# Wider split-precision matmuls for the attention and convolution projections: 512-column products, new bank assignment and a two-engine evacuation

A Trainium2 kernel in raw Bass, reviewed for correctness before it was run.

## The reference

~~~python
import math
import jax, jax.numpy as jnp
from jax import lax
import numpy as np
D_MODEL = 1024
BATCH = 1
SEQ = 256
DEPTH = 1
N_Q_HEADS = 8
N_KV_HEADS = 4
GQA_GROUP = N_Q_HEADS // N_KV_HEADS
HEAD_DIM = 128
WINDOW = 128
BLOCK = 128
N_HALO = -(-WINDOW // BLOCK)
NEG_INF = -1e30
CONV_CH = D_MODEL
CONV_WIDTH = 31
CONV_PAD = (CONV_WIDTH - 1) // 2
CONV_IN_W = 2 * CONV_CH
Q_W = N_Q_HEADS * HEAD_DIM
KV_W = N_KV_HEADS * HEAD_DIM
GATE_W = 2 * D_MODEL
Q_OFF = CONV_IN_W
K_OFF = Q_OFF + Q_W
V_OFF = K_OFF + KV_W
G_OFF = V_OFF + KV_W
IN_WIDTH = G_OFF + GATE_W
N_GROUPS = 4
EXPERTS_PER_GROUP = 8
N_EXPERTS = N_GROUPS * EXPERTS_PER_GROUP
TOP_K = 2
EXPERT_HIDDEN = D_MODEL // 4
LN_EPS = 1e-5
DEEPNORM_ALPHA = (2.0 * DEPTH) ** 0.25
DEEPNORM_BETA = (8.0 * DEPTH) ** -0.25
kernel_name = "hybrid_conv_swa_hmoe_encoder"
def layer_norm(x, g, b):
    xf = x.astype(jnp.float32)
    mu = xf.mean(-1, keepdims=True)
    var = jnp.square(xf - mu).mean(-1, keepdims=True)
    return ((xf - mu) * lax.rsqrt(var + LN_EPS) * g + b).astype(x.dtype)
def conformer_conv(u, w_dw, b_dw, ln_g, ln_b, w_proj):
    a, gate = jnp.split(u, 2, axis=-1)
    h = a * jax.nn.sigmoid(gate)
    h = lax.conv_general_dilated(
        h, w_dw[:, None, :].astype(h.dtype), window_strides=(1,),
        padding=((CONV_PAD, CONV_PAD),),
        dimension_numbers=("NWC", "WIO", "NWC"),
        feature_group_count=CONV_CH) + b_dw
    h = jax.nn.silu(layer_norm(h, ln_g, ln_b))
    return h @ w_proj
def windowed_gqa(q, k, v, sink, slopes):
    B, S = q.shape[0], q.shape[1]
    nb = S // BLOCK
    span = (2 * N_HALO + 1) * BLOCK
    qb = q.reshape(B, nb, BLOCK, N_KV_HEADS, GQA_GROUP, HEAD_DIM)
    def band(t):
        tp = jnp.pad(t, ((0, 0), (N_HALO * BLOCK, N_HALO * BLOCK), (0, 0), (0, 0)))
        tp = tp.reshape(B, nb + 2 * N_HALO, BLOCK, N_KV_HEADS, HEAD_DIM)
        return jnp.concatenate([tp[:, o:o + nb] for o in range(2 * N_HALO + 1)], axis=2)
    kb, vb = band(k), band(v)
    s = jnp.einsum("bnqhgd,bnshd->bnhgqs", qb, kb,
                   preferred_element_type=jnp.float32) * (HEAD_DIM ** -0.5)
    qi = jnp.arange(BLOCK)[:, None]
    kj = jnp.arange(span)[None, :]
    rel = kj - N_HALO * BLOCK - qi
    kpos = jnp.arange(nb)[:, None, None] * BLOCK - N_HALO * BLOCK + kj
    valid = (jnp.abs(rel) <= WINDOW)[None] & (kpos >= 0) & (kpos < S)
    dist = jnp.abs(rel).astype(jnp.float32)
    alibi = -slopes.reshape(N_KV_HEADS, GQA_GROUP)[:, :, None, None] * dist
    s = jnp.where(valid[None, :, None, None], s + alibi, NEG_INF)
    sk = sink.astype(jnp.float32).reshape(N_KV_HEADS, GQA_GROUP)[:, :, None, None]
    m = jnp.maximum(s.max(-1, keepdims=True), sk)
    p = jnp.exp(s - m)
    p = p / (p.sum(-1, keepdims=True) + jnp.exp(sk - m))
    o = jnp.einsum("bnhgqs,bnshd->bnqhgd", p.astype(v.dtype), vb)
    return o.reshape(B, S, Q_W).astype(q.dtype)
def hierarchical_moe(x, w_rg, b_rg, w_re, b_re, w_gate_up, w_down):
    B, S, D = x.shape
    t = x.reshape(B * S, D)
    g_logits = (t @ w_rg + b_rg).astype(jnp.float32)
    g_prob = jax.nn.softmax(g_logits, axis=-1)
    g_idx = jnp.argmax(g_logits, axis=-1)
    g_w = jnp.take_along_axis(g_prob, g_idx[:, None], axis=-1)
    e_logits = (t @ w_re + b_re).astype(jnp.float32).reshape(-1, N_GROUPS, EXPERTS_PER_GROUP)
    e_in = jnp.take_along_axis(e_logits, g_idx[:, None, None], axis=1)[:, 0]
    e_prob = jax.nn.softmax(e_in, axis=-1)
    top_w, top_i = lax.top_k(e_prob, TOP_K)
    top_w = top_w / top_w.sum(-1, keepdims=True)
    expert_id = g_idx[:, None] * EXPERTS_PER_GROUP + top_i
    weight = g_w * top_w
    comb = (jax.nn.one_hot(expert_id, N_EXPERTS, dtype=jnp.float32) * weight[..., None]).sum(1)
    out = jnp.zeros((B * S, D), jnp.float32)
    for e in range(N_EXPERTS):
        hg, hu = jnp.split(t @ w_gate_up[e], 2, axis=-1)
        out = out + comb[:, e:e + 1] * ((jax.nn.silu(hg) * hu) @ w_down[e])
    return out.astype(x.dtype).reshape(B, S, D)
def setup_inputs(seed: int = 0) -> dict:
    key = jax.random.key(seed)
    ks = jax.random.split(key, 24)
    L, D = DEPTH, D_MODEL
    f32 = jnp.float32
    def nrm(k, shape, scale):
        return jax.random.normal(k, shape, f32) * scale
    x = nrm(ks[0], (BATCH, SEQ, D), 1.0)
    w_in = nrm(ks[1], (L, D, IN_WIDTH), D ** -0.5)
    w_in = w_in.at[:, :, V_OFF:V_OFF + KV_W].multiply(DEEPNORM_BETA)
    return {
        "x": x,
        "w_in": w_in,
        "b_gate": nrm(ks[2], (L, GATE_W), 0.02),
        "w_dw": nrm(ks[3], (L, CONV_WIDTH, CONV_CH), CONV_WIDTH ** -0.5),
        "b_dw": nrm(ks[4], (L, CONV_CH), 0.02),
        "conv_ln_g": 1.0 + nrm(ks[5], (L, CONV_CH), 0.02),
        "conv_ln_b": nrm(ks[6], (L, CONV_CH), 0.02),
        "w_conv_proj": nrm(ks[7], (L, CONV_CH, D), CONV_CH ** -0.5),
        "attn_sink": nrm(ks[8], (L, N_Q_HEADS), 0.5),
        "w_attn_proj": nrm(ks[9], (L, Q_W, D), Q_W ** -0.5),
        "w_out": nrm(ks[10], (L, D, D), D ** -0.5 * DEEPNORM_BETA),
        "ln1_g": 1.0 + nrm(ks[11], (L, D), 0.02),
        "ln1_b": nrm(ks[12], (L, D), 0.02),
        "w_router_group": nrm(ks[13], (L, D, N_GROUPS), D ** -0.5),
        "b_router_group": nrm(ks[14], (L, N_GROUPS), 0.01),
        "w_router_expert": nrm(ks[15], (L, D, N_EXPERTS), D ** -0.5),
        "b_router_expert": nrm(ks[16], (L, N_EXPERTS), 0.01),
        "w_gate_up": nrm(ks[17], (L, N_EXPERTS, D, 2 * EXPERT_HIDDEN), D ** -0.5),
        "w_down": nrm(ks[18], (L, N_EXPERTS, EXPERT_HIDDEN, D), EXPERT_HIDDEN ** -0.5 * DEEPNORM_BETA),
        "ln2_g": 1.0 + nrm(ks[19], (L, D), 0.02),
        "ln2_b": nrm(ks[20], (L, D), 0.02),
    }
def reference(x, w_in, b_gate, w_dw, b_dw, conv_ln_g, conv_ln_b, w_conv_proj, attn_sink,
              w_attn_proj, w_out, ln1_g, ln1_b, w_router_group, b_router_group,
              w_router_expert, b_router_expert, w_gate_up, w_down, ln2_g, ln2_b):
    B, S, _ = x.shape
    slopes = jnp.exp2(-8.0 * jnp.arange(1, N_Q_HEADS + 1, dtype=jnp.float32) / N_Q_HEADS)
    for l in range(DEPTH):
        proj = x @ w_in[l]
        conv_u = proj[..., :Q_OFF]
        q = proj[..., Q_OFF:K_OFF].reshape(B, S, N_Q_HEADS, HEAD_DIM)
        k = proj[..., K_OFF:V_OFF].reshape(B, S, N_KV_HEADS, HEAD_DIM)
        v = proj[..., V_OFF:G_OFF].reshape(B, S, N_KV_HEADS, HEAD_DIM)
        gates = jax.nn.sigmoid(proj[..., G_OFF:] + b_gate[l])
        g_conv, g_attn = gates[..., :D_MODEL], gates[..., D_MODEL:]
        conv_out = conformer_conv(conv_u, w_dw[l], b_dw[l], conv_ln_g[l], conv_ln_b[l], w_conv_proj[l])
        attn_out = windowed_gqa(q, k, v, attn_sink[l], slopes) @ w_attn_proj[l]
        mixed = (g_conv * conv_out + g_attn * attn_out) @ w_out[l]
        x = layer_norm(DEEPNORM_ALPHA * x + mixed, ln1_g[l], ln1_b[l])
        moe = hierarchical_moe(x, w_router_group[l], b_router_group[l], w_router_expert[l],
                               b_router_expert[l], w_gate_up[l], w_down[l])
        x = layer_norm(DEEPNORM_ALPHA * x + moe, ln2_g[l], ln2_b[l])
    return x
_drawn_inputs = setup_inputs
def setup_inputs(seed=0):
    import zlib
    import numpy as np
    out = dict(_drawn_inputs(seed))
    spreads = {}
    factors = {'b_gate': 8.0,
     'b_dw': 7.782,
     'conv_ln_g': 8.0,
     'conv_ln_b': 8.0,
     'attn_sink': 42.046,
     'b_router_group': 5.963,
     'b_router_expert': 17.347,
     'ln2_g': 8.122,
     'ln2_b': 8.38}
    for name, (base, spread) in spreads.items():
        noise = np.random.default_rng([zlib.crc32(name.encode()), seed]).standard_normal(out[name].shape)
        drawn = base * np.exp(spread * noise) if base else spread * noise
        out[name] = __import__('jax').numpy.asarray(drawn.astype(out[name].dtype))
    for name, factor in factors.items():
        out[name] = (out[name] * factor).astype(out[name].dtype)
    return out
~~~

## The kernel before

This version passed the check below.

Parts that the change does not touch are left out, as marked.

~~~python
from contextlib import ExitStack
import concourse.bass as bass
import numpy as np
from concourse import mybir
F32 = mybir.dt.float32
F32R = mybir.dt.float32r
I32 = mybir.dt.int32
ALU = mybir.AluOpType
ACT = mybir.ActivationFunctionType
X_AXIS = mybir.AxisListType.X
P = 128
D = 1024
SEQ = 256
HEADS, KV_HEADS = 8, 4
CONV_WIDTH = 31
PAD = (CONV_WIDTH - 1) // 2
WINDOW = 128
GROUPS, PER_GROUP = 4, 8
EXPERTS = GROUPS * PER_GROUP
HIDDEN = D // 4
LN_EPS = 1e-5
ALPHA = 2.0 ** 0.25
SCALE = float(P) ** -0.5
FAR = 3e32
NEVER = 1e30
NO_LOGIT = -8e30
KT = D // P
TT = SEQ // P
HT = HIDDEN // P
LOGITS = GROUPS + EXPERTS
HALF_ROWS = P // 2
NEEDLES = 8
HALF = 512
ORDER = [c for i in range(KT) for c in (i, KT + i)]
ORDER += list(range(16, 32)) + list(range(40, 48)) + list(range(32, 40))
N_IN = len(ORDER)
B_ATTN, B_CONV, B_OUT = N_IN, N_IN + KT, N_IN + 2 * KT
N_BLOCKS = N_IN + 3 * KT
Q_BLOCK, V_BLOCK, GATE_BLOCK = 16, 28, 32
WARM_START, WARM_ROUTE, WARM_PLACE = 3, 7, 1
RAW = 4
SPLIT = 2
PSUM_PAIRS = 3
DVE_TAPS = KT * CONV_WIDTH
# ... lines 45 to 52 left out
B_MEAN, B_VAR = 44, B_ATTN
B_SILU = 52
B_NORM = 36
OVER_FREE = 61
NATIVE = (0, 1)
def split_block(n):
    return [b for b in range(N_BLOCKS) if b not in NATIVE][n]
def splits_before(b):
    return b - sum(n < b for n in NATIVE)
WIN = 64
PAIRS = EXPERTS // 2
WINDOWS = SEQ // WIN
ROUTED = 2 * SEQ
SLOTS = 4
GU_N = KT * 2 * HIDDEN
GU_HALF = GU_N // 2
WD_N = HT * D
SLOT_N = GU_N + WD_N
EXTRA, GU_HOMES = SLOTS, SLOTS + 2
LATE, FIRST, WD_HOMES = SLOTS, SLOTS + 2, SLOTS + 4
RING = 3
# ... lines 74 to 83 left out
C_IDENT, C_TRI, C_IOTA = 0, P, 2 * P
C_RANK4 = C_IOTA + ROUTED
C_TOKEN = C_RANK4 + GROUPS
C_END = C_TOKEN + TT
A_BGATE = 0
A_WDW = 16
A_BDW = A_WDW + KT * CONV_WIDTH
A_LNG = A_BDW + KT
A_LNB = A_LNG + KT
A_LN1 = A_LNB + KT
A_END = A_LN1 + 2 * KT
R_BIAS, R_SINK, R_END = 0, LOGITS, LOGITS + HEADS
# ... lines 96 to 107 left out
def encoder_kernel(nc, first, x, consts, dists, chan, rows, w_in, w_attn, w_conv, w_out, ln1, ln2, w_router,
                   w_gate_up, w_down, out):
    with ExitStack() as ctx:
        def sb(name, shape, dt=F32):
            return ctx.enter_context(nc.sbuf_tensor(name, shape, dt))
        def sem(name):
            return ctx.enter_context(nc.semaphore(name))
# ... lines 115 to 117 left out
        par = sb("par", [P, A_END])
        row = sb("row", [P, R_END])
        xt = sb("xt", [P, TT, D])
        raw = sb("raw", [P, RAW, D])
        gates = sb("gates", [P, 18, SEQ])
        kT_at = nc.sbuf_base
        kT = sb("kT", [P, KV_HEADS, SEQ])
        pT_at = nc.sbuf_base
        pT = sb("pT", [P, 2, TT, SEQ])
        sig_at = nc.sbuf_base
        sig = sb("sig", [P, 2, SEQ])
        wr_sb = sb("wr", [P, KT * LOGITS + HALF_ROWS // 2])
        wr = wr_sb[:, 0:KT * LOGITS].rearrange("p (k n) -> p k n", k=KT)
        x_at = nc.sbuf_base
        x_hi, x_lo = sb("x_hi", [P, KT, SEQ], F32R), sb("x_lo", [P, KT, SEQ], F32R)
        a_at = nc.sbuf_base
        a_hi, a_lo = sb("a_hi", [P, KT, SEQ], F32R), sb("a_lo", [P, KT, SEQ], F32R)
        w_hi = sb("w_hi", [P, SPLIT, D], F32R)
        w_lo_at = nc.sbuf_base
        w_lo = sb("w_lo", [P, SPLIT, D], F32R)
        ones = sb("ones", [P, P])
        mean_ones = sb("mean_ones", [P, P])
        eps = sb("eps", [P, 1])
        small = sb("small", [P, 8, 2 * HEADS])
        stat = sb("stat", [P, TT, 2, 6])
        mv = sb("mv", [P, TT, 5])
        rt = sb("rt", [P, 10, TT, EXPERTS])
        rs = sb("rs", [P, 16, TT])
        rg = sb("rg", [P, 3, TT, GROUPS])
        info_sb = sb("info", [P, 2, TT, 6], F32R)
        load_f = sb("load_f", [1, 1])
        load_i = sb("load_i", [1, 1], I32)
# ... lines 150 to 168 left out
        native_w = packed[:, :, SEQ:]
        ln_rows = raw[:, 2:4, :]
        ln2_rows = slots[:, 2, 0:2 * D].rearrange("p (a n) -> p a n", a=2)
        rt_flat = rt[:].rearrange("p a t e -> p (a t e)")
        bias_wr = rt_flat[:, 0:KT * LOGITS].rearrange("p (k n) -> p k n", k=KT)
        wr_sums = rt_flat[:, KT * LOGITS:(KT + 2) * LOGITS].rearrange("p (a n) -> p a n", a=2)
        masked = rt[:, 1:3, :, :].rearrange("p a t e -> p (a t e)")[:, 0:TT * (EXPERTS + NEEDLES)].rearrange(
            "p (t n) -> p t n", t=TT)
        parts = [kT[:, 0, i * P:(i + 1) * P] for i in range(TT)]
        both_halves = kT[:, 1, 64:64 + LOGITS]
        needles = rt[:, 3, 0, 0:TT * NEEDLES].rearrange("p (t n) -> p t n", t=TT)
        x1T = raw[:, 0:2, :].rearrange("p a (b t) -> p (a b) t", t=SEQ)
        x1_hi = x_hi[:].rearrange("p i t -> p (i t)").rearrange("p (t n) -> p t n", t=TT)
        x1_lo = x_lo[:].rearrange("p i t -> p (i t)").rearrange("p (t n) -> p t n", t=TT)
        compact = w_hi[:, 1, :].rearrange("p (t n) -> p t n", t=TT)
        xgT = gates[:].rearrange("p a t -> p (a t)").rearrange("p (k n) -> p k n", k=KT)
        y_hi, y_lo = w_hi[:, 0, :], w_lo[:, 0, :]
        first_places = w_hi[:, 0, 0:2 * SEQ].rearrange("p (t n) -> p t n", t=TT)
        spare_sb = nc.alloc_sbuf_tensor_at("spare", [P, 2, GU_HALF], F32, offset=a_at)
        late_sb = nc.alloc_sbuf_tensor_at("late", [P, 2, GU_HALF], F32, offset=x_at)
        weight_sb = nc.alloc_sbuf_tensor_at("weights", [P, 2, TT, EXPERTS], F32R, offset=sig_at + 4 * SEQ)
        sums_sb = nc.alloc_sbuf_tensor_at("sums", [P, 2, P], F32R, offset=kT_at + 4 * 2 * SEQ)
        onehot_sb = nc.alloc_sbuf_tensor_at("onehot", [P, TT, EXPERTS], F32R, offset=kT_at + 4 * 3 * SEQ)
        gat_sb = nc.alloc_sbuf_tensor_at("gat", [P, 2, TT, P], F32R, offset=pT_at)
        def gu_home(e, c):
            h = gu_home_of(e)
# ... lines 195 to 227 left out
        bank = [ctx.enter_context(nc.psum_tensor(f"bank{i}", [P, HALF], F32)) for i in range(8)]
# ... lines 229 to 258 left out
        x_hi_done, x_lo_done = sem("x_hi_done"), sem("x_lo_done")
        w_hi_done, w_lo_done = sem("w_hi_done"), sem("w_lo_done")
        block_done = sem("block_done")
        sigmoid_done, glu_done = sem("sigmoid_done"), sem("glu_done")
        qkv_copied, gates_done = sem("qkv_copied"), sem("gates_done")
        half_done, taps_done = sem("half_done"), sem("taps_done")
        denominators_done = sem("denominators_done")
        scores_done, scores_read = sem("scores_done"), sem("scores_read")
        neg_max_done, exp_done, sink_in, sink_exp = (
            sem(n) for n in ("neg_max_done", "exp_done", "sink_in", "sink_exp"))
        prob_ready, p_turned, p_copied = sem("prob_ready"), sem("p_turned"), sem("p_copied")
        pv_done, o_hi_done, o_lo_done = sem("pv_done"), sem("o_hi_done"), sem("o_lo_done")
        attn_gated, conv_gated, merged = sem("attn_gated"), sem("conv_gated"), sem("merged")
        m_hi_done, m_lo_done = sem("m_hi_done"), sem("m_lo_done")
        mean_done, centered, squared, var_done = (sem(n) for n in ("mean_done", "centered", "squared", "var_done"))
        summed, squares_summed = sem("summed"), sem("squares_summed")
        std_done, scaled, silu_done, c_lo_done = (sem(n) for n in ("std_done", "scaled", "silu_done", "c_lo_done"))
        dve_step = sem("dve_step")
        ln_var, ln_std, z_shift, x1_hi_done, x1_lo_done = (
            sem(n) for n in ("ln_var", "ln_std", "z_shift", "x1_hi_done", "x1_lo_done"))
        wr_summed, wr_means_done, wr_ready, sums_ready = (
            sem(n) for n in ("wr_summed", "wr_means_done", "wr_ready", "sums_ready"))
        out_done, r_copied, z_done, x1_set = (sem(n) for n in ("out_done", "r_copied", "z_done", "x1_set"))
        r_turned, rT_by_act, rT_by_dve, logits_done = (
            sem(n) for n in ("r_turned", "rT_by_act", "rT_by_dve", "logits_done"))
        parts_done, parts_copied = sem("parts_done"), sem("parts_copied")
# ... lines 285 to 316 left out
        def gu_bank(p):
            return bank[6] if is_pair(p, 1) else bank[0]
        def block_of(b):
            if b < B_ATTN:
                return w_in[ORDER[b]]
            if b < B_CONV:
                return w_attn[b - B_ATTN]
            if b < B_OUT:
                return w_conv[b - B_CONV]
            return w_out[(b - B_OUT) * P:(b - B_OUT + 1) * P, :]
        def raw_of(b):
            return (b - len(NATIVE)) % RAW
        def raw_loads(b):
            return (b - len(NATIVE)) // RAW + (2 if raw_of(b) == 0 else 1)
        def wait_pair_read(eng, q):
            if q < Q_BLOCK // 2:
                eng.wait_ge(glu_done, q + 1)
            elif q < GATE_BLOCK // 2:
                eng.wait_ge(qkv_copied, q - Q_BLOCK // 2 + 1)
            elif q < N_IN // 2:
                eng.wait_ge(gates_done, q - GATE_BLOCK // 2 + 1)
            elif q < B_CONV // 2:
                eng.wait_ge(attn_gated, q - N_IN // 2 + 1)
            else:
                eng.wait_ge(conv_gated, q - B_CONV // 2 + 1)
        block = ctx.enter_context(nc.Block())
        @block.sync
        def _(sp):
# ... lines 345 to 359 left out
            for b in range(3, N_BLOCKS):
                if b >= 2 + RAW:
                    sp.wait_ge(w_lo_done, 2 * splits_before(b - RAW) + 2)
                sp.dma_start(raw[:, raw_of(b), :], block_of(b)).then_inc(raw_loaded[raw_of(b)], 16)
                if b == 5:
# ... lines 365 to 381 left out
                if b == OVER_FREE:
                    sp.wait_ge(silu_done, KT)
                    sp.wait_ge(c_lo_done, KT)
                    sp.wait_ge(pv_done, HEADS)
                if OVER_FREE <= b < OVER_FREE + 8 and (b - OVER_FREE) % 2 == 0:
# ... lines 387 to 391 left out
            load_down(1)
            sp.wait_ge(w_lo_done, 2 * splits_before(N_BLOCKS))
            sp.dma_start(ln_rows, ln1.broadcast_to([P, 2, D])).then_inc(s_ln1, 16)
            sp.wait_ge(out_done, 2 * TT)
            load_gate_up(5)
            def refill(p):
                for c in range(2):
                    sp.wait_ge(gu_done if c else gu_half_done, p - RING + 1)
                    for e in (2 * p, 2 * p + 1):
                        load_half(e, c)
# ... lines 402 to 435 left out
        def _(pool):
# ... lines 437 to 442 left out
            def split_lo(b):
                n = splits_before(b)
                for h in range(2):
                    m = slice(h * HALF, (h + 1) * HALF)
                    pool.wait_ge(w_hi_done, 2 * n + h + 1)
                    nc.gpsimd.tensor_tensor(w_lo[:, n % SPLIT, m], raw[:, raw_of(b), m],
                                            w_hi[:, n % SPLIT, m].bitcast(F32), ALU.subtract).then_inc(w_lo_done, 1)
            for b in range(N_BLOCKS):
                if b not in NATIVE:
# ... lines 452 to 464 left out
            for t in range(TT):
                pool.wait_ge(x1_set, t + 1)
                nc.gpsimd.tensor_tensor(xt[:, t, :], xt[:, t, :], ln_rows[:, 1, :], ALU.add).then_inc(x1_set, 1)
            pool.wait_ge(down_done, 2)
            nc.gpsimd.memset(xgT[:, :, ROUTED:], 0.0).then_inc(pads_set, 1)
# ... lines 470 to 491 left out
            pool.wait_ge(scaled_z, 1)
            nc.gpsimd.tensor_tensor(first_half, first_half, ln2_rows[:, 1, 0:HALF], ALU.add).then_inc(result_by_pool, 1)
        @block.scalar
        def _(act):
            def split_hi(b, halves=(0, 1)):
                n = splits_before(b)
                for h in halves:
# ... lines 499 to 503 left out
                    if n >= SPLIT and h == 0:
                        act.wait_ge(half_done, n - SPLIT + 1)
                    elif n >= SPLIT:
                        act.wait_ge(block_done, split_block(n - SPLIT) + 1)
                    nc.scalar.copy(w_hi[:, n % SPLIT, m], raw[:, raw_of(b), m]).then_inc(w_hi_done, 1)
            def evacuate(q):
                src = pair_bank[q % PSUM_PAIRS]
                act.wait_ge(block_done, 2 * q + 2)
                if q < Q_BLOCK // 2:
                    if q >= 2:
                        act.wait_ge(glu_done, q - 1)
                    nc.scalar.activation(sig[:, q % 2, :], src[:, SEQ:], ACT.Sigmoid).then_inc(sigmoid_done, 1)
                elif V_BLOCK // 2 <= q < GATE_BLOCK // 2:
                    act.wait_ge(block_done, GATE_BLOCK)
                    nc.scalar.copy(v_sb[:, q - V_BLOCK // 2, :], src[:]).then_inc(qkv_copied, 1)
                elif q < GATE_BLOCK // 2:
                    n = 2 * (q - Q_BLOCK // 2)
                    dst = qT[:, n:n + 2, :] if n < HEADS else kT[:, n - 8:n - 6, :]
                    nc.scalar.copy(dst, src[:].rearrange("p (a t) -> p a t", a=2)).then_inc(qkv_copied, 1)
                elif q < N_IN // 2:
                    if q == GATE_BLOCK // 2:
                        act.wait_ge(s_par, 16)
                        act.wait_ge(x_lo_done, KT)
                    for j in range(2):
                        c = ORDER[2 * q + j] - GATE_BLOCK
                        ins = nc.scalar.activation(gates[:, c, :], src[:, j * SEQ:(j + 1) * SEQ], ACT.Sigmoid,
                                                   bias=par[:, A_BGATE + c:A_BGATE + c + 1])
                    ins.then_inc(gates_done, 1)
                elif q >= B_CONV // 2:
                    m = q - B_CONV // 2
                    act.wait_ge(merged, m + 1)
                    nc.scalar.copy(a_hi[:, 2 * m:2 * m + 2, :], gates[:, 2 * m:2 * m + 2, :]).then_inc(m_hi_done, 1)
            def exponentials(h):
                act.wait_ge(neg_max_done, h // 2 + 1)
                for t in range(TT):
                    ins = nc.scalar.activation(prob[:, h, t, :], prob[:, h, t, :], ACT.Exp, scale=SCALE,
                                               bias=small[:, 1, TT * h + t:TT * h + t + 1],
                                               accum_out=small[:, 2, TT * h + t:TT * h + t + 1])
                ins.then_inc(exp_done, 1)
            def normalize(h):
                for t in range(TT):
                    ins = nc.scalar.mul(prob[:, h, t, :], prob[:, h, t, :], small[:, 7, TT * h + t:TT * h + t + 1])
                ins.then_inc(prob_ready, 1)
            def copy_pT(h):
                act.wait_ge(p_turned, h + 1)
                if h >= 2:
                    act.wait_ge(pv_done, h - 1)
                nc.scalar.copy(pT[:, h % 2, :, :], t_bank[:].rearrange("p (a t) -> p a t", a=2)).then_inc(p_copied, 1)
            def split_o(h):
                act.wait_ge(pv_done, h + 1)
                nc.scalar.copy(a_hi[:, h, :], o_bank[h % 2][:, 0:SEQ]).then_inc(o_hi_done, 1)
            def conv_silu(tiles):
                act.wait_ge(x_lo_done, KT)
                act.wait_ge(block_done, N_IN)
                for i in tiles:
                    act.wait_ge(scaled, i // 2 + 1)
# ... lines 560 to 565 left out
            for k in range(KT):
                act.wait_ge(s_first[k], 16)
                nc.scalar.copy(x_hi[:, k, :], xT_raw[:, k, :]).then_inc(x_hi_done, 1)
                if k in (5, 7):
                    split_hi(2, ((k - 5) // 2,))
# ... lines 571 to 610 left out
            def copy_r(n, t, c):
                act.wait_ge(out_done, n + 1)
                nc.scalar.copy(xt[:, t, c * HALF:(c + 1) * HALF], out_bank[2 * t + c][:]).then_inc(r_copied, 1)
            def copy_rT(n, t, c):
                act.wait_ge(r_turned, n + 1)
# ... lines 616 to 621 left out
            def split_x1(t, c):
                m = slice(c * HALF, (c + 1) * HALF)
                nc.scalar.copy(x1_hi[:, t, m], xt[:, t, m]).then_inc(x1_hi_done, 1)
            nc.scalar.activation(sig[:, 0, 0:1], eps[:, 0:1], ACT.Sqrt)
            for n, (t, c) in enumerate(((0, 0), (1, 0), (0, 1), (1, 1))):
# ... lines 627 to 659 left out
            def copy_hT(p):
                act.wait_ge(h_turned, p + 1)
                if from_pair(p, 1):
                    act.wait_ge(down_done, 2 * p)
                nc.scalar.copy(hT, turn_bank[:, 0:HT * P].rearrange("p (k n) -> p k n", k=HT)).then_inc(hT_copied, 1)
            def split_y_hi(p):
                for c in range(2):
# ... lines 667 to 672 left out
            def copy_sorted():
                act.wait_ge(down_done, 2)
                act.wait_ge(x1_set, 2 * TT)
                for k in range(0, KT, 2):
# ... lines 677 to 679 left out
                    if k >= 4:
                        act.wait_ge(xgT_even, k // 2 + 1)
                        nc.scalar.mul(out_bank[k % 4][:], xt[:, k % 4 // 2, 0:HALF], ALPHA).then_inc(sums_by_act, 1)
            def pair(p, u):
                swish(p)
# ... lines 685 to 730 left out
        def _(dve):
# ... lines 732 to 765 left out
            def sum_tiles():
                while tiles_in[0] < KT and done[0] >= CONV_WIDTH * (tiles_in[0] + 2):
# ... lines 768 to 773 left out
                    if m == KT - 2:
                        nc.vector.tensor_tensor(sig[:], so_far, acc[:, m:m + 2, :], ALU.add).then_inc(summed, 1)
                    else:
                        chained(nc.vector.tensor_tensor(total_bank, so_far, acc[:, m:m + 2, :], ALU.add))
# ... lines 778 to 783 left out
            def sum_squares():
                for m in range(2, KT, 2):
                    dve.wait_ge(squared, m // 2 + 1)
                    so_far = square[:, 0:2, :] if m == 2 else square_bank
                    if m == KT - 2:
                        nc.vector.tensor_tensor(sig[:], so_far, square[:, m:m + 2, :],
                                                ALU.add).then_inc(squares_summed, 1)
                    else:
                        chained(nc.vector.tensor_tensor(square_bank, so_far, square[:, m:m + 2, :], ALU.add))
            def scale():
                dve.wait_ge(std_done, 1)
                chained(nc.vector.reciprocal(rstd_bank[:, 0:SEQ], sig[:, 0, :]))
                for m in range(0, KT, 2):
                    nc.vector.tensor_tensor(acc[:, m:m + 2, :], acc[:, m:m + 2, :],
                                            rstd_bank[:, 0:SEQ].unsqueeze(1).broadcast_to([P, 2, SEQ]),
                                            ALU.mult).then_inc(scaled, 1)
            def evacuate(q):
                src = pair_bank[q % PSUM_PAIRS]
                if q < Q_BLOCK // 2:
                    dve.wait_ge(sigmoid_done, q + 1)
                    nc.vector.tensor_tensor(h_pad[:, q, PAD:PAD + SEQ], src[:, 0:SEQ], sig[:, q % 2, :],
                                            ALU.mult).then_inc(glu_done, 1)
                    dve.wait_ge(glu_done, q + 1)
                elif N_IN // 2 <= q < B_CONV // 2:
                    m = q - N_IN // 2
                    dve.wait_ge(block_done, 2 * q + 2)
                    dve.wait_ge(gates_done, N_IN // 2 - GATE_BLOCK // 2)
                    g = gates[:, KT + 2 * m:KT + 2 * m + 2, :]
                    nc.vector.tensor_tensor(g, src[:].rearrange("p (a t) -> p a t", a=2), g,
                                            ALU.mult).then_inc(attn_gated, 1)
                elif q >= B_CONV // 2:
                    m = q - B_CONV // 2
                    g, other = gates[:, 2 * m:2 * m + 2, :], gates[:, KT + 2 * m:KT + 2 * m + 2, :]
                    dve.wait_ge(block_done, 2 * q + 2)
                    nc.vector.tensor_tensor(g, src[:].rearrange("p (a t) -> p a t", a=2), g,
                                            ALU.mult).then_inc(conv_gated, 1)
                    dve.wait_ge(conv_gated, m + 1)
                    dve.wait_ge(attn_gated, m + 1)
                    nc.vector.tensor_tensor(g, g, other, ALU.add).then_inc(merged, 1)
                    dve.wait_ge(m_hi_done, m + 1)
                    nc.vector.tensor_tensor(a_lo[:, 2 * m:2 * m + 2, :], g,
                                            a_hi[:, 2 * m:2 * m + 2, :].bitcast(F32),
                                            ALU.subtract).then_inc(m_lo_done, 1)
            def take_scores(h):
                dve.wait_ge(scores_done, h + 1)
                slope = 2.0 ** (-8.0 * (h + 1) / HEADS)
                nc.vector.scalar_tensor_tensor(prob[:, h, :, :].rearrange("p t n -> p (t n)"), dist, -slope / SCALE,
                                               score_bank[h % 2][:], ALU.mult, ALU.add).then_inc(scores_read, 1)
                if h % 2:
                    dve.wait_ge(scores_read, h + 1)
# ... lines 834 to 842 left out
            def sinks():
                dve.wait_ge(neg_max_done, HEADS // 2)
                nc.vector.tensor_tensor(small[:, 3, :].rearrange("p (h t) -> p h t", h=HEADS),
                                        small[:, 1, :].rearrange("p (h t) -> p h t", h=HEADS),
                                        row[:, R_SINK:R_SINK + HEADS].unsqueeze(2).broadcast_to([P, HEADS, TT]),
                                        ALU.add).then_inc(sink_in, 1)
            def denominators():
                dve.wait_ge(exp_done, HEADS)
# ... lines 851 to 853 left out
            def split_o(h):
                dve.wait_ge(o_hi_done, h + 1)
                nc.vector.tensor_tensor(a_lo[:, h, :], o_bank[h % 2][:, 0:SEQ], a_hi[:, h, :].bitcast(F32),
                                        ALU.subtract).then_inc(o_lo_done, 1)
            for k in range(KT):
                dve.wait_ge(x_hi_done, k + 1)
                nc.vector.tensor_tensor(x_lo[:, k, :], xT_raw[:, k, :], x_hi[:, k, :].bitcast(F32),
                                        ALU.subtract).then_inc(x_lo_done, 1)
            for b in range(N_BLOCKS):
# ... lines 863 to 897 left out
                if b == B_CONV - 2:
# ... lines 899 to 901 left out
                    nc.vector.tensor_tensor(row[:, R_BIAS:R_BIAS + LOGITS], row[:, R_BIAS:R_BIAS + LOGITS],
                                            wr_bank[:, 1, :], ALU.add).then_inc(wr_ready, 1)
                if b == B_OUT + 2:
                    nc.vector.memset(needles, NO_LOGIT)
# ... lines 906 to 918 left out
                if B_SILU < b <= B_SILU + KT // 2:
                    for i in range(2 * (b - B_SILU - 1), 2 * (b - B_SILU)):
                        dve.wait_ge(silu_done, i + 1)
                        nc.vector.tensor_tensor(x_lo[:, i, :], acc[:, i, :], x_hi[:, i, :].bitcast(F32),
                                                ALU.subtract).then_inc(c_lo_done, 1)
                if b in (B_OUT - 5, B_OUT - 3):
                    t = (b - B_OUT + 5) // 2
                    if t == 0:
                        dve.wait_ge(s_xt, 16)
                        dve.wait_ge(written, 1)
                    for c in range(2):
                        nc.vector.tensor_scalar(out_bank[2 * t + c][:], xt[:, t, c * HALF:(c + 1) * HALF], ALPHA, None,
# ... lines 931 to 984 left out
            chained(ins)
            nc.vector.tensor_scalar(onehot, marked[:, :, 0:EXPERTS], NEVER, None, ALU.is_equal).then_inc(onehot_done, 1)
            nc.vector.tensor_scalar(rs[:, 2, :], largest[:, :, 0], -1.0, None, ALU.mult)
            nc.vector.tensor_tensor(rg[:, 0, :, :], g_log, per_token(rs[:, 0, :], GROUPS),
# ... lines 989 to 1054 left out
            def copy_sorted():
                dve.wait_ge(down_done, 2)
                dve.wait_ge(x1_set, 2 * TT)
                for k in range(1, KT, 2):
                    dve.wait_ge(gathered, k + 1)
                    nc.vector.tensor_scalar(xgT[:, k, 0:ROUTED], out_bank[k % 4][:], ln1_gain(k), ln1_shift(k),
                                            ALU.mult, ALU.add).then_inc(xgT_odd, 1)
                    if k >= 4:
                        dve.wait_ge(xgT_odd, k // 2 + 1)
# ... lines 1064 to 1087 left out
            for t in range(TT):
                if t == 0:
                    chained(nc.vector.tensor_reduce(load_f[:], rt[0:1, 9, 0, :], X_AXIS, ALU.max))
                nc.vector.scalar_tensor_tensor(compact[:, t, :], iota, rs[:, 14, t:t + 1], first_choice[:, t, :],
                                               ALU.is_equal, ALU.add).then_inc(compact_built, 1)
            for w in range(WINDOWS + 1):
                nc.vector.tensor_scalar(starts_f[:, w, :], rt[0:1, 9, 1, :], float(WIN * w), float(ROUTED),
# ... lines 1095 to 1136 left out
            nc.vector.scalar_tensor_tensor(xt[:, 0, HALF:], r, mv[:, 0, 3:4], ln2_rows[:, 1, HALF:], ALU.mult,
                                           ALU.add).then_inc(result, 1)
        @block.tensor
        def _(pe):
            mm = nc.tensor.matmul
            def three_products(dst, pairs, first, last, **kw):
                (ah, al), (bh, bl) = pairs
                mm(dst, ah, bh, start=first, stop=False, **kw)
                mm(dst, ah, bl, start=False, stop=False, **kw)
                return mm(dst, al, bh, start=False, stop=last, **kw)
            def column_block(b, hi, lo, tile_ready=None):
                q = b // 2
                dst = pair_bank[q % PSUM_PAIRS][:, (b % 2) * SEQ:(b % 2 + 1) * SEQ]
                if b % 2 == 0 and q >= PSUM_PAIRS:
                    wait_pair_read(pe, q - PSUM_PAIRS)
                n = splits_before(b)
                for k in range(KT):
                    if k % 4 == 0:
                        pe.wait_ge(w_lo_done, 2 * n + k // 4 + 1)
                    if tile_ready is not None:
                        pe.wait_ge(tile_ready, k + 1)
                    w = slice(k * P, (k + 1) * P)
                    ins = three_products(dst, ((w_hi[:, n % SPLIT, w], w_lo[:, n % SPLIT, w]),
                                               (hi[:, k, :], lo[:, k, :])), k == 0, k == KT - 1)
                    if k == 3:
                        ins.then_inc(half_done, 1)
                ins.then_inc(block_done, 1)
            def native_blocks():
                for k in range(KT):
                    pe.wait_ge(s_first[k], 16)
                    for b in NATIVE:
                        ins = mm(pair_bank[0][:, b * SEQ:(b + 1) * SEQ], native_w[:, k, b * P:(b + 1) * P],
                                 xT_raw[:, k, :], start=(k == 0 and b == 0), stop=(k == KT - 1), skip_group_check=True)
                ins.then_inc(block_done, len(NATIVE))
            def value_block(b):
                n = splits_before(b)
                for a in range(2):
                    k = 2 * (b - V_BLOCK) + a
                    if k == 0:
                        for t in range(TT):
                            wait_pair_read(pe, V_BLOCK // 2 + t - PSUM_PAIRS)
                    pe.wait_ge(w_lo_done, 2 * n + a + 1)
                    m = slice(a * HALF, (a + 1) * HALF)
                    for t in range(TT):
# ... lines 1181 to 1184 left out
                    if a == 0:
                        ins.then_inc(half_done, 1)
                ins.then_inc(block_done, 1)
            def scores(h):
                if h == 0:
# ... lines 1190 to 1205 left out
            def values(h):
# ... lines 1207 to 1210 left out
                if h >= 2:
                    pe.wait_ge(o_lo_done, h - 1)
                for kb in range(TT):
                    ins = mm(o_bank[h % 2][:, 0:SEQ], v_sb[:, kb, (h // 2) * P:(h // 2 + 1) * P],
                             pT[:, h % 2, kb, :], start=(kb == 0), stop=(kb == TT - 1))
                ins.then_inc(pv_done, 1)
            def keep_warm(dst, count, unread=warm):
                for _ in range(count):
                    mm(dst, ones[:], unread, start=True, stop=True)
            def average(dst, done, first):
                for a in range(2):
                    ins = mm(dst, mean_ones[:], sig[:, a, :], start=(first and a == 0), stop=(a == 1),
# ... lines 1223 to 1229 left out
            for b in range(len(NATIVE), N_IN):
# ... lines 1231 to 1236 left out
                else:
                    column_block(b, x_hi, x_lo)
                if 29 <= b <= 32:
                    scores(2 * (b - 29))
                    scores(2 * (b - 29) + 1)
                if 37 <= b < 37 + HEADS:
                    turn_p(b - 37)
                if 38 <= b < 38 + HEADS:
                    values(b - 38)
                if b == B_MEAN:
                    pe.wait_ge(summed, 1)
                    average(mean_bank, mean_done, True)
            for b in range(B_ATTN, B_CONV):
                column_block(b, a_hi, a_lo, o_lo_done if b == B_ATTN else None)
                if b == B_VAR:
                    pe.wait_ge(squares_summed, 1)
                    average(var_bank, var_done, False)
                if b == B_VAR + 3:
                    pe.wait_ge(p_copied, HEADS)
                    pe.wait_ge(wr_summed, 1)
                    mm(wr_bank[:, 0, :], mean_ones[:], wr_sums[:, 0, :], start=True, stop=True)
                    mm(wr_bank[:, 1, :], ones[:], wr_sums[:, 1, :], start=True, stop=True).then_inc(wr_means_done, 1)
            pe.wait_ge(wr_ready, 1)
            for n in (2, 3):
                ins = mm(out_bank[n][:], a_hi[:, 0, 0:P], a_hi[:, 0:2, :], start=True, stop=True)
            ins.then_inc(written, 1)
            for b in range(B_CONV, B_OUT):
                column_block(b, x_hi, x_lo, c_lo_done if b == B_CONV else None)
            pe.wait_ge(residual_set, 2 * TT)
            for b in range(B_OUT, N_BLOCKS):
                k = b - B_OUT
                s = splits_before(b)
                pe.wait_ge(m_lo_done, k // 2 + 1)
                for c in range(2):
                    pe.wait_ge(w_lo_done, 2 * s + c + 1)
                    for t in range(TT):
                        n = slice(c * HALF, (c + 1) * HALF)
                        m = slice(t * P, (t + 1) * P)
                        ins = three_products(out_bank[2 * t + c][:], ((a_hi[:, k, m], a_lo[:, k, m]),
                                             (w_hi[:, s % SPLIT, n], w_lo[:, s % SPLIT, n])), False, k == KT - 1,
                                             skip_group_check=True)
                        if b == N_BLOCKS - 1:
                            ins.then_inc(out_done, 1)
                    if c == 0 and b < N_BLOCKS - 1:
                        ins.then_inc(half_done, 1)
                if b < N_BLOCKS - 1:
                    ins.then_inc(block_done, 1)
            def turn_r(n, t, c):
                pe.wait_ge(r_copied, n + 1)
# ... lines 1286 to 1321 left out
            mm(bank[4][:, EXPERTS:TT * EXPERTS], ones_r, onehot[:, 0, :], start=False, stop=True,
               skip_group_check=True).then_inc(ranks_done, 1)
            mm(bank[5][:, 0:EXPERTS], ones_r, onehot[:, 0, :], start=True, stop=False)
            mm(bank[5][:, 0:EXPERTS], ones_r, onehot[:, 1, :], start=False, stop=True).then_inc(ranks_done, 1)
            keep_warm(bank[2][:, 0:SEQ], WARM_PLACE, iota[:, 0:SEQ])
            def gather_first():
# ... lines 1328 to 1339 left out
            def gather_sorted():
                pe.wait_ge(compact_built, TT)
                pe.wait_ge(h_ready, 2)
                for k in range(KT):
                    if k >= 4:
                        pe.wait_ge(xgT_odd if k % 2 else xgT_even, (k - 4) // 2 + 1)
                    n = slice(k * P, (k + 1) * P)
                    for t in range(TT):
# ... lines 1348 to 1383 left out
            def turn_h(p):
                pe.wait_ge(h_ready, p + 1)
                pe.wait_ge(info_copied, 2 if is_pair(p, 0) else p + 1)
                for k in range(HT):
                    ins = nc.tensor.transpose(turn_bank[:, k * P:(k + 1) * P], h_sb[:, k * P:(k + 1) * P], ident)
# ... lines 1389 to 1400 left out
            def scatter(p, u, c):
                if c == 0:
                    pe.wait_ge(scatter_built, p + 1)
                if is_pair(p, 0):
                    pe.wait_ge(sums_by_dve if c else sums_by_act, TT)
                whole = is_pair(p, PAIRS - 1) and c == 1
                if whole:
# ... lines 1408 to 1410 left out
                for t in range(TT):
# ... lines 1412 to 1414 left out
                    if whole:
                        ins = mm(dst, s.bitcast(F32), y_last, start=False, stop=True, skip_group_check=True)
                        ins.then_inc(scattered if t == TT - 1 else last_done, 1)
                        continue
                    mm(dst, s, y_hi[:, n], start=False, stop=False, skip_group_check=True)
# ... lines 1420 to 1470 left out
            for c in range(2):
                pe.wait_ge(centred_rows, c + 1)
                mm(out_bank[2 + c][:], std_diagonal, ln2_rows[:, 1, c * HALF:(c + 1) * HALF], start=False, stop=True,
                   skip_group_check=True).then_inc(offset_added, 1)
def kernel(x, w_in, b_gate, w_dw, b_dw, conv_ln_g, conv_ln_b, w_conv_proj, attn_sink, w_attn_proj, w_out,
           ln1_g, ln1_b, w_router_group, b_router_group, w_router_expert, b_router_expert, w_gate_up, w_down,
# ... lines 1477 to 1517 left out
    for name, a in arrays.items():
        sent[f"in_{name}"] = np.ascontiguousarray(a)
        args.append(nc.dram_tensor(f"in_{name}", a.shape, F32, kind="ExternalInput").ap())
    out = nc.dram_tensor("out_x", (SEQ, D), F32, kind="ExternalOutput").ap()
# ... lines 1522 to 1525 left out
~~~

## The change

The three split products per weight tile in the attention and convolution projections become two instructions. `w_hi` multiplies the hi and lo activations together in one 512-column matmul, and `w_lo` times hi is added to the first half. Each block then fills a whole PSUM bank, so ScalarE copies the second half into the idle `pT` buffer and VectorE adds the first half before gating. The hi and lo tensors are joined as `x_both` and `a_both`. Banks 6 and 7 help to double-buffer the pairs, and the matmuls that set the written-bits of `out_bank[2]` and `out_bank[3]` move to suit.

~~~diff
--- before.py
+++ after.py
@@ -128,11 +128,13 @@
         sig = sb("sig", [P, 2, SEQ])
         wr_sb = sb("wr", [P, KT * LOGITS + HALF_ROWS // 2])
         wr = wr_sb[:, 0:KT * LOGITS].rearrange("p (k n) -> p k n", k=KT)
         x_at = nc.sbuf_base
-        x_hi, x_lo = sb("x_hi", [P, KT, SEQ], F32R), sb("x_lo", [P, KT, SEQ], F32R)
+        x_both = sb("x_both", [P, 2, KT, SEQ], F32R)
+        x_hi, x_lo = x_both[:, 0, :, :], x_both[:, 1, :, :]
         a_at = nc.sbuf_base
-        a_hi, a_lo = sb("a_hi", [P, KT, SEQ], F32R), sb("a_lo", [P, KT, SEQ], F32R)
+        a_both = sb("a_both", [P, 2, KT, SEQ], F32R)
+        a_hi, a_lo = a_both[:, 0, :, :], a_both[:, 1, :, :]
         w_hi = sb("w_hi", [P, SPLIT, D], F32R)
         w_lo_at = nc.sbuf_base
         w_lo = sb("w_lo", [P, SPLIT, D], F32R)
         ones = sb("ones", [P, P])
@@ -177,10 +179,10 @@
         parts = [kT[:, 0, i * P:(i + 1) * P] for i in range(TT)]
         both_halves = kT[:, 1, 64:64 + LOGITS]
         needles = rt[:, 3, 0, 0:TT * NEEDLES].rearrange("p (t n) -> p t n", t=TT)
         x1T = raw[:, 0:2, :].rearrange("p a (b t) -> p (a b) t", t=SEQ)
-        x1_hi = x_hi[:].rearrange("p i t -> p (i t)").rearrange("p (t n) -> p t n", t=TT)
-        x1_lo = x_lo[:].rearrange("p i t -> p (i t)").rearrange("p (t n) -> p t n", t=TT)
+        x1_hi = x_hi.rearrange("p i t -> p (i t)").rearrange("p (t n) -> p t n", t=TT)
+        x1_lo = x_lo.rearrange("p i t -> p (i t)").rearrange("p (t n) -> p t n", t=TT)
         compact = w_hi[:, 1, :].rearrange("p (t n) -> p t n", t=TT)
         xgT = gates[:].rearrange("p a t -> p (a t)").rearrange("p (k n) -> p k n", k=KT)
         y_hi, y_lo = w_hi[:, 0, :], w_lo[:, 0, :]
         first_places = w_hi[:, 0, 0:2 * SEQ].rearrange("p (t n) -> p t n", t=TT)
@@ -268,8 +270,9 @@
             sem(n) for n in ("neg_max_done", "exp_done", "sink_in", "sink_exp"))
         prob_ready, p_turned, p_copied = sem("prob_ready"), sem("p_turned"), sem("p_copied")
         pv_done, o_hi_done, o_lo_done = sem("pv_done"), sem("o_hi_done"), sem("o_lo_done")
         attn_gated, conv_gated, merged = sem("attn_gated"), sem("conv_gated"), sem("merged")
+        part_copied = sem("part_copied")
         m_hi_done, m_lo_done = sem("m_hi_done"), sem("m_lo_done")
         mean_done, centered, squared, var_done = (sem(n) for n in ("mean_done", "centered", "squared", "var_done"))
         summed, squares_summed = sem("summed"), sem("squares_summed")
         std_done, scaled, silu_done, c_lo_done = (sem(n) for n in ("std_done", "scaled", "silu_done", "c_lo_done"))
@@ -327,8 +330,15 @@
         def raw_of(b):
             return (b - len(NATIVE)) % RAW
         def raw_loads(b):
             return (b - len(NATIVE)) // RAW + (2 if raw_of(b) == 0 else 1)
+        def wide_bank(b):
+            q = b // 2
+            if q % 2 == 0:
+                return bank[b % 2]
+            return bank[2] if b % 2 == 0 else bank[6 if b < B_CONV else 7]
+        def second_part(q):
+            return pT[:, q % 2, :, :]
         def wait_pair_read(eng, q):
             if q < Q_BLOCK // 2:
                 eng.wait_ge(glu_done, q + 1)
             elif q < GATE_BLOCK // 2:
@@ -528,9 +538,15 @@
                         c = ORDER[2 * q + j] - GATE_BLOCK
                         ins = nc.scalar.activation(gates[:, c, :], src[:, j * SEQ:(j + 1) * SEQ], ACT.Sigmoid,
                                                    bias=par[:, A_BGATE + c:A_BGATE + c + 1])
                     ins.then_inc(gates_done, 1)
-                elif q >= B_CONV // 2:
+                elif q >= B_ATTN // 2:
+                    if q >= B_ATTN // 2 + 2:
+                        wait_pair_read(act, q - 2)
+                    for j in range(2):
+                        ins = nc.scalar.copy(second_part(q)[:, j, :], wide_bank(2 * q + j)[:, SEQ:])
+                    ins.then_inc(part_copied, 1)
+                if q >= B_CONV // 2:
                     m = q - B_CONV // 2
                     act.wait_ge(merged, m + 1)
                     nc.scalar.copy(a_hi[:, 2 * m:2 * m + 2, :], gates[:, 2 * m:2 * m + 2, :]).then_inc(m_hi_done, 1)
             def exponentials(h):
@@ -796,8 +812,14 @@
                 for m in range(0, KT, 2):
                     nc.vector.tensor_tensor(acc[:, m:m + 2, :], acc[:, m:m + 2, :],
                                             rstd_bank[:, 0:SEQ].unsqueeze(1).broadcast_to([P, 2, SEQ]),
                                             ALU.mult).then_inc(scaled, 1)
+            def add_parts(q):
+                dve.wait_ge(part_copied, q - B_ATTN // 2 + 1)
+                for j in range(2):
+                    part = second_part(q)[:, j, :]
+                    ins = nc.vector.tensor_tensor(part, wide_bank(2 * q + j)[:, 0:SEQ], part, ALU.add)
+                chained(ins)
             def evacuate(q):
                 src = pair_bank[q % PSUM_PAIRS]
                 if q < Q_BLOCK // 2:
                     dve.wait_ge(sigmoid_done, q + 1)
@@ -807,17 +829,17 @@
                 elif N_IN // 2 <= q < B_CONV // 2:
                     m = q - N_IN // 2
                     dve.wait_ge(block_done, 2 * q + 2)
                     dve.wait_ge(gates_done, N_IN // 2 - GATE_BLOCK // 2)
+                    add_parts(q)
                     g = gates[:, KT + 2 * m:KT + 2 * m + 2, :]
-                    nc.vector.tensor_tensor(g, src[:].rearrange("p (a t) -> p a t", a=2), g,
-                                            ALU.mult).then_inc(attn_gated, 1)
+                    nc.vector.tensor_tensor(g, second_part(q), g, ALU.mult).then_inc(attn_gated, 1)
                 elif q >= B_CONV // 2:
                     m = q - B_CONV // 2
                     g, other = gates[:, 2 * m:2 * m + 2, :], gates[:, KT + 2 * m:KT + 2 * m + 2, :]
                     dve.wait_ge(block_done, 2 * q + 2)
-                    nc.vector.tensor_tensor(g, src[:].rearrange("p (a t) -> p a t", a=2), g,
-                                            ALU.mult).then_inc(conv_gated, 1)
+                    add_parts(q)
+                    nc.vector.tensor_tensor(g, second_part(q), g, ALU.mult).then_inc(conv_gated, 1)
                     dve.wait_ge(conv_gated, m + 1)
                     dve.wait_ge(attn_gated, m + 1)
                     nc.vector.tensor_tensor(g, g, other, ALU.add).then_inc(merged, 1)
                     dve.wait_ge(m_hi_done, m + 1)
@@ -1160,8 +1182,28 @@
                                                (hi[:, k, :], lo[:, k, :])), k == 0, k == KT - 1)
                     if k == 3:
                         ins.then_inc(half_done, 1)
                 ins.then_inc(block_done, 1)
+            def wide_block(b, both, hi, tile_ready=None):
+                q = b // 2
+                dst = wide_bank(b)
+                if b < B_ATTN + 3:
+                    wait_pair_read(pe, b - 27)
+                elif b % 2 == 0:
+                    wait_pair_read(pe, q - 2)
+                n = splits_before(b)
+                for k in range(KT):
+                    if k % 4 == 0:
+                        pe.wait_ge(w_lo_done, 2 * n + k // 4 + 1)
+                    if tile_ready is not None:
+                        pe.wait_ge(tile_ready, k + 1)
+                    w = slice(k * P, (k + 1) * P)
+                    mm(dst[:].rearrange("p (a t) -> p a t", a=2), w_hi[:, n % SPLIT, w], both[:, :, k, :],
+                       start=(k == 0), stop=False)
+                    ins = mm(dst[:, 0:SEQ], w_lo[:, n % SPLIT, w], hi[:, k, :], start=False, stop=(k == KT - 1))
+                    if k == 3:
+                        ins.then_inc(half_done, 1)
+                ins.then_inc(block_done, 1)
             def native_blocks():
                 for k in range(KT):
                     pe.wait_ge(s_first[k], 16)
                     for b in NATIVE:
@@ -1246,9 +1288,9 @@
                 if b == B_MEAN:
                     pe.wait_ge(summed, 1)
                     average(mean_bank, mean_done, True)
             for b in range(B_ATTN, B_CONV):
-                column_block(b, a_hi, a_lo, o_lo_done if b == B_ATTN else None)
+                wide_block(b, a_both, a_hi, o_lo_done if b == B_ATTN else None)
                 if b == B_VAR:
                     pe.wait_ge(squares_summed, 1)
                     average(var_bank, var_done, False)
                 if b == B_VAR + 3:
@@ -1256,13 +1298,15 @@
                     pe.wait_ge(wr_summed, 1)
                     mm(wr_bank[:, 0, :], mean_ones[:], wr_sums[:, 0, :], start=True, stop=True)
                     mm(wr_bank[:, 1, :], ones[:], wr_sums[:, 1, :], start=True, stop=True).then_inc(wr_means_done, 1)
             pe.wait_ge(wr_ready, 1)
-            for n in (2, 3):
-                ins = mm(out_bank[n][:], a_hi[:, 0, 0:P], a_hi[:, 0:2, :], start=True, stop=True)
-            ins.then_inc(written, 1)
             for b in range(B_CONV, B_OUT):
-                column_block(b, x_hi, x_lo, c_lo_done if b == B_CONV else None)
+                if b == B_CONV + 2:
+                    pe.wait_ge(attn_gated, KT // 2)
+                    for n in (2, 3):
+                        ins = mm(out_bank[n][:], a_hi[:, 0, 0:P], a_hi[:, 0:2, :], start=True, stop=True)
+                    ins.then_inc(written, 1)
+                wide_block(b, x_both, x_hi, c_lo_done if b == B_CONV else None)
             pe.wait_ge(residual_set, 2 * TT)
             for b in range(B_OUT, N_BLOCKS):
                 k = b - B_OUT
                 s = splits_before(b)
~~~

## The check

The check is the build for the chip, then a run in the instruction-level simulator with its race detector on. The run must end, and the outputs must be finite and agree with the reference within bounds. The ways it can end:

A. it passes
B. a data race: two accesses to the same memory (SBUF, PSUM or DRAM) that nothing orders, a PSUM bank conflict among them
C. a semaphore race: a wait that different increments can meet, or an increment or clear that is not ordered with a wait and can change what the wait sees
D. deadlock or hang: instructions wait on each other for ever, whether the build finds the cycle, the simulator stops, or the run times out
E. NaN or inf turns up in an output or on the way
F. wrong values: finite, but they differ from the reference by more than the check allows
G. a read of memory that was never written or still holds another tile's data, or an access out of bounds
H. the build refuses the kernel: no space, an operand or instruction that the hardware rules do not allow, or a check of the builder such as low-precision accumulation
I. the chip stops the program with an error

## The review, before the run

Block numbers: `B_ATTN` = 48, `B_CONV` = 56, `B_OUT` = 64. The wide blocks are pairs q = 24..31. The definitions of `pair_bank`, `out_bank` and `o_bank`, and the engine loops that call `evacuate`, are not shown.

**Products.** `both[:, :, k, :]` is [P, 2, 256], and the destination is one bank of 512 fp32. `start` at k = 0 clears and overwrites the whole bank. `w_lo` times hi then adds into columns 0:256, so the two halves sum to the old three products. Only the first half receives `stop=True`, which is harmless on the chip. A strict group check is a small risk.

**PSUM reuse.**
- Blocks 48, 49 and 50 wait for pairs 21, 22 and 23 (`gates_done` 6, 7, 8), which match banks 0, 1 and 2 if `pair_bank` is the first three banks.
- Block 51 takes bank 6 with no wait of its own. Block 48 has already waited for all eight `o_lo_done`, which covers an `o_bank` there.
- Blocks 52, 54 and 56 wait for `attn_gated` 1, 2, 3, and block 58 for 4. Blocks 60 and 62 wait for `conv_gated` 1 and 2. Each covers both banks of pair q-2, because the gating multiply follows both reads.
- Bank 7 at block 59 comes after all of `c_lo_done`, so the layer-norm temporaries are finished.
- ScalarE and VectorE read a pair's banks in turn through `part_copied`.

**pT reuse.** The first copies wait for `block_done` 50, which is after `values(7)` on the in-order PE. Later copies wait for pair q-2 to be gated. `part_copied` rises once per pair, eight in all, against waits of 1..8. `chained(ins)` orders the adds before the multiply.

**Deadlock.** VectorE now waits for ScalarE in pairs 24..27. ScalarE's old `elif q >= B_CONV // 2` suggests that `evacuate` was already called for those pairs. A cycle would need `conv_silu` ahead of `evacuate(24)` on ScalarE and `scale` behind it on VectorE. `B_SILU` = 52 makes that unlikely.

**Layout.** `x_both` and `a_both` occupy the same bytes as before, so the overlays at `x_at` and `a_at` hold. `add_parts` has one PSUM input per instruction.

**The moved written-bit matmuls deserve the least trust.** `mm(out_bank[n][:], a_hi[:, 0, 0:P], a_hi[:, 0:2, :], ...)` used to run before block 56. It now runs under `if b == B_CONV + 2`, after block 57 and before block 58. The destination side is covered: `attn_gated` 4 releases bank 6 and `wr_ready` releases `wr_bank`.

The source side is a different matter. For q = 28, m = 0, ScalarE executes `nc.scalar.copy(a_hi[:, 2 * m:2 * m + 2, :], ...)`, which overwrites exactly `a_hi[:, 0:2, :]`. Its waits are `block_done` 58, `attn_gated` 3 and `merged` 1.

`block_done` reaches 58 when block 57 ends, before the moved matmuls have run. `merged` 1 comes from VectorE, which needs only `block_done` 58, `part_copied` 5 and the gated counts. The added wait `attn_gated` 4 holds the PE and does nothing for ScalarE.

In the old order the matmuls preceded block 56, so `block_done` 58 implied that they had finished. Now a PE read of `a_hi[:, 0:2, :]` and a ScalarE write of it have no edge between them.

The `written` semaphore is visibly waited on only by VectorE at iteration 59 (`B_OUT - 5`). With evacuation at odd b, `evacuate(28)` has already gone out ahead of that wait.

An accidental edge would need ScalarE to run `split_hi(60)`, which waits for half of block 58, before that copy. With `split_hi(b + 2)` followed by `evacuate(b // 2)`, it has only reached block 59, which waits for block 57.

The products are discarded by the residual write, so values would probably stay right. A detector that follows ordering would still report the pair.

Chances: A 22%, B 62%, C 2%, D 5%, E 1%, F 2%, G 1%, H 4%, I 1%.

Forecast: B.

## The result

The version failed with a data race.

~~~text
RaceCondition: Single-core race (core 0)
WRITE(a_both) without proper synchronization with prior op READ(a_both) which is PE instruction #1309, but this WRITE is only synchronized with PE instructions through #1307.
Prior Instruction I-4659 :  PE Matmult out=[dt.float32@bank6_set:[[512, 128], [1, 512]]] in=[dt.float32r@a_both_set:[[4096, 128], [1, 512]], dt.float32r@a_both_set:[[4096, 128], [1, 128]]] start_tensor_calc=True stop_tensor_calc=True tile_size=(128, 128) tile_position=(0, 0)  update:S[written]++1
Current Instruction I-1436 : ACT TensorCopy wait:S[merged]>=1 out=[dt.float32r@a_both_set:[[4096, 128], [1, 512]]] in=[dt.float32@gates_set:[[4608, 128], [1, 512]]]  update:S[m_hi_done]++1
~~~

## The repair

A later version passed the same check. Against the failing version:

~~~diff
--- before.py
+++ after.py
@@ -1297,19 +1297,19 @@
                     pe.wait_ge(p_copied, HEADS)
                     pe.wait_ge(wr_summed, 1)
                     mm(wr_bank[:, 0, :], mean_ones[:], wr_sums[:, 0, :], start=True, stop=True)
                     mm(wr_bank[:, 1, :], ones[:], wr_sums[:, 1, :], start=True, stop=True).then_inc(wr_means_done, 1)
             pe.wait_ge(wr_ready, 1)
             for b in range(B_CONV, B_OUT):
                 if b == B_CONV + 2:
                     pe.wait_ge(attn_gated, KT // 2)
                     for n in (2, 3):
-                        ins = mm(out_bank[n][:], a_hi[:, 0, 0:P], a_hi[:, 0:2, :], start=True, stop=True)
+                        ins = mm(out_bank[n][:], x_hi[:, 0, 0:P], x_hi[:, 0:2, :], start=True, stop=True)
                     ins.then_inc(written, 1)
                 wide_block(b, x_both, x_hi, c_lo_done if b == B_CONV else None)
             pe.wait_ge(residual_set, 2 * TT)
             for b in range(B_OUT, N_BLOCKS):
                 k = b - B_OUT
                 s = splits_before(b)
                 pe.wait_ge(m_lo_done, k // 2 + 1)
                 for c in range(2):
                     pe.wait_ge(w_lo_done, 2 * s + c + 1)
~~~

## Why

**The two accesses.** The reader is the pair of relocated matmuls, `ins = mm(out_bank[n][:], a_hi[:, 0, 0:P], a_hi[:, 0:2, :], start=True, stop=True)`. They run on the PE under `if b == B_CONV + 2`, after block 57 and before block 58.

The writer is ScalarE's `nc.scalar.copy(a_hi[:, 2 * m:2 * m + 2, :], gates[:, 2 * m:2 * m + 2, :])`. The message shows it with `wait:S[merged]>=1`. Since the code waits for `m + 1`, this is m = 0, or q = 28, and it overwrites `a_hi[:, 0:2, :]`. That is exactly the moving operand of the matmuls, and it contains their stationary operand too.

**What the writer waits for.** `evacuate(28)` waits for `block_done` 2 * 28 + 2 = 58. Blocks 0 and 1 together add two to `block_done` and each later block up to 70 adds one, so the value after such a block b is b + 1. It reaches 58 on the last matmul of block 57.

The other waits add nothing later:
- `wait_pair_read(act, 26)` asks for `attn_gated` 3.
- `merged` 1 comes from VectorE, which needed `block_done` 58, `part_copied` 5, `attn_gated` 1 and its own `conv_gated` 1.

No wait in this chain depends on a PE instruction after block 57.

**How the message follows.** The tool says the write is ordered with the PE only "through #1307" and names #1309 as the unordered read. Instruction #1309 writes bank 6 and carries `update:S[written]++1`, so it is the second matmul, n = 3. If the numbers are consecutive, #1308 is the first one and #1307 is the end of block 57. The first matmul reads the same bytes and has the same missing edge, although the tool names only the second.

**Why the old order was sound.** The matmuls came before block 56, so `block_done` 58 implied they were complete. The move put them after the increment that the writer waits for. The new line `pe.wait_ge(attn_gated, KT // 2)` holds the PE until the earlier contents of the bank are read. It protects the destination and gives ScalarE no edge.

**The repair.** The only changed line takes both operands from `x_hi` in place of `a_hi`. The reads leave the bytes that ScalarE rewrites, so the conflict is gone rather than hidden.

`x_hi` is complete at that point, because block 56 waited for `c_lo_done` up to 8 and each of those follows `silu_done`. Blocks 58 to 63 still read `x_hi` later on the same in-order engine. Anything ordered after those reads is therefore also ordered after the two matmuls. One shown rewrite is `split_x1` into `x1_hi`, whose input goes through `copy_r` and its wait on `out_done`.

The choice of operand does not affect the result. VectorE multiplies `xt` by `ALPHA` into the whole of each `out_bank`, after `written`, so the products are thrown away. Shapes and dtype are unchanged.

Since the repaired version passed with only this line different, the check finds no fault in the wide blocks, the new banks, `add_parts` or the reuse of `pT` themselves, although the new bank assignment is why the matmuls moved.

**Not settled.** The run stops at the first report, so what comes after it is not shown. Two other repairs could be tried, neither of them run: making ScalarE wait for `written` before the m = 0 copy, or placing the matmuls and the `attn_gated` wait back before block 56 at the price of a PE stall.

## On a chip

Probably no harm: the matmuls could read a mixture of old and new `a_hi`, but VectorE replaces their products in the whole bank before anything uses them, and the written-bits are set whatever the data. This rests on the code and on the PSUM page of the Trainium skill, which says that VectorE writes leave those bits alone; nothing was run on a chip.

## The review in hindsight

The forecast was right and named the same pair that the tool reported. The deciding step was asking of the moved matmuls not only who owns their destination banks but who next writes their source: "`block_done` reaches 58 when block 57 ends, before the moved matmuls have run." Seeing that `attn_gated` 4 "holds the PE and does nothing for ScalarE" closed the obvious escape.

The remaining doubt, a possible accidental edge through `split_hi(60)`, depended on engine loops that are left out, and the review said what order it supposed. The report, which orders the write only through #1307, settles that no such edge existed. The remark that values would probably stay right also agrees with the code. There is no real flaw to name.

## What to carry to other kernels

When an instruction moves later in one engine's order, list every wait elsewhere that used an increment after its old place as proof that it had finished, and test each against the new place. Do this for its sources as well as its destination, because a wait added on the moving engine holds that engine and by itself gives no edge to another engine that overwrites the source. An instruction whose result is discarded still reads its operands, and the race detector counts those reads. If the data does not matter, operands that are already complete there and that later PE instructions still read are candidates, as in the passing repair; check that whatever next overwrites them waits for one of those later reads.
